# Two layers of stick-breaking and windowed sink attention with gated projections

A Trainium2 kernel in raw Bass, and a series of changes to it. Each change is traced through the code, then its result is given.

`layer_steps` builds one list, `STEPS`, and in each of the two layers every compute engine walks that list and runs the steps that concern it. The tensor engine projects three token chunks per weight tile into a two-bank ring using high and low parts of weights and activations, and it makes the attention scores, turns and outputs. The scalar engine copies, squares and applies the activation functions, the vector engine does the norms, scans, gating and adds, GpSimd and, for some rows, the vector engine make the low parts by subtraction, and SP moves weights, the swapped halves for rope and the spilled `X`. Several buffers share bytes: `P_late` and `SQ` lie at `x_base`, `P_early` lies over `mix`, and `dvT` and `vT` serve first the values and then the rope input. Semaphore counts, taken from tables computed over `STEPS`, order all of it.

## The inputs

The reference program's inputs, by name, type and shape:

~~~text
x: float32 [1, 1024, 1024]
meta_tokens: float32 [16, 1024]
norm_g: float32 [2, 1024]
w_in: float32 [2, 1024, 3328]
w_out: float32 [2, 1024, 1024]
sinks: float32 [2, 8]
final_norm_g: float32 [1024]
~~~

## The kernel

This version passes the check below. Parts that the changes do not touch are left out, as marked.

~~~python
from contextlib import ExitStack
import numpy as np
import concourse.bass as bass
from concourse import mybir
F32 = mybir.dt.float32
F32R = mybir.dt.float32r
ACT = mybir.ActivationFunctionType
ALU = mybir.AluOpType
AX = mybir.AxisListType
DEPTH, D, SEQ, META = 2, 1024, 1024, 16
L = META + SEQ
HD = 64
PAIRS = 4
KT = D // 128
BLOCKS = 1 + SEQ // 128
DIN = 3328
SCALE = HD ** -0.5
EPS = 1e-6
CHUNKS = [(0, 400), (400, 384), (784, 256)]
IN_TILES = DIN // 128
TILES = IN_TILES + KT
Z_RING, T_RING, PT_RING, O_RING = 2, 2, 5, 2
P_RING, P_SLOT = 3, 688
REST_RING = 3
def q_start(b):
    return 0 if b == 0 else META + 128 * (b - 1)
def n_queries(b):
    return META if b == 0 else 128
def chunk_of(token):
    return max(c for c in range(3) if CHUNKS[c][0] <= token)
def key_segments(b):
    nk = META + 128 * b
    n = -(-nk // 512)
    step = -(-nk // (8 * n)) * 8
    cuts = list(range(0, nk, step)) + [nk]
    return [(cuts[i], cuts[i + 1]) for i in reversed(range(len(cuts) - 1))]
def tile_order():
    order = []
    for p in range(PAIRS):
        v, q, k, g = ("v", p, 1024 + 128 * p), ("q", p, 128 * p), ("k", p, 512 + 128 * p), ("g", p, 1536 + 128 * p)
        order += [v, g, q, k] if p == 0 else [v, q, k, g]
    order += [("sv", 0, 2688), ("sk", 0, 2560)]
    for kind, s in (("sq", 0), ("sq", 1), ("sg", 0), ("sg", 1), ("sq", 2), ("sq", 3), ("sg", 2), ("sg", 3)):
        order.append((kind, s, (2048 if kind == "sq" else 2816) + 64 * s))
    return order
ORDER = tile_order()
TILE_OF = {(kind, p): j for j, (kind, p, _) in enumerate(ORDER)}
WEIGHT = dict(Z=1.0, T=0.6, R=0.0, AV=0.6, AV_rest=0.15, SZ=0.7, SD=0.0, ST=0.4, SAV=1.0, gate=0.0, split=0.0)
OUT_ORDER = [4, 5, 6, 7, 2, 3, 0, 1]
EARLY_OUTS = {(0, 0): ("SAV", 14), (1, 0): ("SAV", 16)}
META_UNIT = 8
UNITS = [(hp, r) for hp in range(2) for r in (0, META_UNIT, 1, 2, 3, 4, 5, 6, 7)]
HALF = len(UNITS) // 2
def unit_chunk(r):
    return 0 if r == META_UNIT else chunk_of(META + 128 * r)
def units_until(hp, c):
    return 1 + max(n for n, (h, r) in enumerate(UNITS) if h == hp and unit_chunk(r) == c)
def rope_tile(kind, s):
    return 0 if kind == "sk" else 1 + s
def layer_steps():
    def proj(kind, p):
        j = TILE_OF[kind, p]
        return [[("proj", j, c)] for c in range(2)] + [[("proj", j, 2)] + ([("split_w", j + 2)] if j + 2 < TILES else [])]
    def sb_unit(p):
        v, q, k, g = (proj(kind, p) for kind in "vqkg")
        v[2].append(("shift_v", p))
        q[0].append(("turn_v", p, 0))
        q[1] += [("turn_v", p, 1), ("turn_v", p, 2)]
        if p == 0:
            start = [("norm", 1, 0), ("high", 1, 0), ("low", 1, 0)] + v[0] + [("norm", 2, 0)] + g[0]
            start += [("high", 2, 0), ("low", 2, 0)]
            return [start, v[1] + g[1], v[2] + g[2]] + q + k
        return v + q + k + g
# ... lines 74 to 82 left out
    def swa_fill():
# ... lines 84 to 88 left out
        return delayed(tasks)
    def lagged(turn, value):
        for step in value:
            waiting.append(step)
        return turn + [waiting.pop(0) for _ in range(len(waiting) - len(value))]
    def sb_attention(p):
        scores = [[("Z", p, b, i) for i in range(len(key_segments(b)))] for b in range(BLOCKS)]
        out = scores[0] + scores[1]
        for b in range(BLOCKS):
            values = []
            if b == 0:
                values.append(lagged([], [("AV_rest", p, b)]))
            for n in range(-(-b // 4)):
                tiles = tuple(range(4 * n, min(4 * n + 4, b)))
                turns = [("T", p, b, 0, tiles), ("T", p, b, 1, tiles)]
                done = [("AV", p, b, tiles, n == 0)] + ([("AV_rest", p, b)] if 4 * n + 4 >= b else [])
                values += [turns[:1], turns[1:] + lagged([], done)]
            ahead = scores[b + 1] if 1 <= b and b + 1 < BLOCKS else []
            out.append(("R", p, b))
            for i, part in enumerate(values):
                out += ahead[-(-i * len(ahead) // len(values)):-(-(i + 1) * len(ahead) // len(values))] + part
        return [(WEIGHT[step[0]], step) for step in out]
    def swa_attention(first, last):
        out = []
        for n in range(first, last):
            out += [("ST", n, part) for part in (("main", "meta") if UNITS[n][1] != META_UNIT else ("meta",))]
            if n + 2 < len(UNITS):
                out.append(("SZ", n + 2))
            out += lagged([], [("SAV", n)])
            if n + 1 < len(UNITS):
                out.append(("SD", n + 1))
        return [(WEIGHT[step[0]], step) for step in out]
    def merge(weighted, fill, lead, pace=1.0):
        total, at, n, out = sum(w for w, _ in weighted), 0.0, 0, []
        for w, step in weighted:
            out.append(step)
            at += w
            while n < len(fill) and (n + lead) * total <= at * len(fill) * pace:
                out += fill[n]
                n += 1
        for rest in fill[n:]:
            out += rest
        return out
    waiting = []
    flat = lambda tasks: [step for task in tasks for step in task]
    steps = [("split_w", 0), ("split_w", 1)] + flat(sb_unit(0))
    window = swa_fill()
    for p in range(PAIRS):
        fill = sb_unit(p + 1) if p + 1 < PAIRS else window[:12]
        steps += merge(sb_attention(p), fill, 0.5)
    steps += [("SZ", 0)] + window[12] + lagged([], []) + window[13] + [("SZ", 1), ("SD", 0)] + flat(window[14:18])
    steps += merge(swa_attention(0, HALF), window[18:24], 0.3, 1.2)
    late = merge(swa_attention(HALF, len(UNITS)), window[24:], 0.5, 1.5) + lagged([], [])
    for n, (hp, r) in enumerate(UNITS):
        c = unit_chunk(r)
        if hp == 1 and n + 1 == units_until(1, c):
            at = max(late.index(("SAV", n)), late.index(("proj", TILE_OF["sg", 3], c))) + 1
            late[at:at] = [("gate", c), ("split", c, 2)]
    for c in range(3):
        at = late.index(("proj", TILE_OF["sg", 3], c)) + 1
        late[at:at] = [("split", c, 0), ("split", c, 1)]
    for (i, c), before in EARLY_OUTS.items():
        late.insert(late.index(before), ("proj", IN_TILES + i, c))
    steps += late
    first_outs = [(0, 0), (1, 0), (0, 1), (1, 1), (0, 2), (1, 2)]
    outs = first_outs + [(i, c) for i in range(2, KT - 2) for c in range(3)] + [(i, c) for c in range(3) for i in (KT - 2, KT - 1)]
    waiting_sum = []
    for i, c in outs:
        j = IN_TILES + i
        steps += ([("proj", j, c)] if (i, c) not in EARLY_OUTS else []) + [("add", i, c), ("square", i, c)]
        waiting_sum.append(("sum", i, c))
        keep = 0 if i == KT - 1 else 1
        while len(waiting_sum) > keep:
            step = waiting_sum.pop(0)
            steps += [step] if step[1] else []
        if c == 2 and j + 2 < TILES:
            steps.append(("split_w", j + 2))
        if (i, c) == (KT - 2, 1):
            steps += [("norm", 0, 1), ("high", 0, 1)]
        if (i, c) == (KT - 1, 1):
            steps.append(("low", 0, 1))
    return steps
STEPS = layer_steps()
def ring_uses():
# ... lines 173 to 229 left out
LAST_BLOCK = [max(b for b in range(BLOCKS) if q_start(b) < a + width) for a, width in CHUNKS]
LAST_TURN = {}
for step_ in STEPS:
    if step_[0] == "T":
        LAST_TURN[step_[1] * BLOCKS + step_[2]] = TURN_AT[step_]
    if step_[0] == "ST":
        LAST_TURN[PAIRS * BLOCKS + step_[1]] = TURN_AT[step_]
SCANS = sum(len(key_segments(b)) for b in range(BLOCKS))
def scans_until(p, b):
    return Z_AT["Z", p, b, len(key_segments(b)) - 1] // 2 + 1
def tile_start(t):
    return 128 * t - META if t else 0
def rest_of(b):
    if b == 0:
        return slice(0, META), slice(0, META), 0, META
    return slice(96, 128), slice(96, 128), 128 * b - META, 32
SPLITS = [step for step in STEPS if step[0] == "split"]
def split_count(c, part, parts):
    at = SPLITS.index(("split", c, part))
    return sum(step[2] in parts for step in SPLITS[:at + 1])
def value_slot(c):
    return 25 if c == 0 else c - 1 if c <= 8 else c + 9
def keys_of(r, u):
    c = 2 * r + u
    if r == META_UNIT or c == 0:
        return 0, META if c else META + 64, 0 if c else 64
    return 80 * (c - 1) + META, 144, 0
OUT_BY_ACT = 4
OUT_COPIES = [(i + 1 + min(i + 1, OUT_BY_ACT), max(0, i + 1 - OUT_BY_ACT)) for i in range(BLOCKS - 1)]
V_META = 25
SPLIT_ROWS = [slice(0, 4), slice(4, 6), slice(6, 8)]
DVE_LINKS = 2 * 3 * (1 + PAIRS) + 5 * len(UNITS) - 2 + PAIRS * BLOCKS
def landed(j):
    return sum(16 * (3 if i >= IN_TILES else 2 if ORDER[i][0] in ("sq", "sg") else 1) for i in range(j % 2, j + 1, 2))
class Tally:
    def __init__(self, sem, per_layer, before=0):
        self.sem, self.per_layer, self.before = sem, per_layer, before
    def at(self, l, k):
        return l * self.per_layer + (self.before + k)
class Chain:
    def __init__(self, eng, sem, per_layer):
        self.eng, self.sem, self.per_layer, self.k, self.l = eng, sem, per_layer, 0, 0
    def link(self, ins):
        ins.then_inc(self.sem, 1)
        self.k += 1
        self.eng.wait_ge(self.sem, self.l * self.per_layer + self.k)
def build(nc, x, meta, params, w_in, w_out, ident_d, rope_d, stick_d, out, h_spill):
    with ExitStack() as ctx:
        def sb(name, shape, dt=F32):
            return ctx.enter_context(nc.sbuf_tensor(name, shape, dt))
        def sem(name):
            return ctx.enter_context(nc.semaphore(name))
        def sb_at(name, shape, offset, dt=F32):
            return nc.alloc_sbuf_tensor_at(name, shape, dt, offset=offset)
        ROW = 4 * L
# ... lines 285 to 290 left out
        UH, UL = sb("UH", [128, KT, L], F32R), sb("UL", [128, KT, L], F32R)
        w_raw = sb("w_raw", [128, 2, KT, 128])
        WH, WL = sb("WH", [128, 2, KT, 128], F32R), sb("WL", [128, 2, KT, 128], F32R)
# ... lines 294 to 296 left out
        PT = sb("PT", [128, PT_RING, 512])
# ... lines 298 to 307 left out
        SQ = sb_at("SQ", [128, 4, 2 * L], x_base, F32R)
        SKH, SKL = sb_at("SKH", [128, 16, 80], kv_base, F32R), sb_at("SKL", [128, 16, 80], kv_base + 5120, F32R)
        kv_stage = sb_at("kv_stage", [128, 2, 1280], kv_base)
        P_early, P_late = sb_at("P_early", [128, 2 * L], mix_base + 6 * ROW), sb_at("P_late", [128, 2 * L], x_base)
        psum = ctx.enter_context(nc.psum_tensor("psum", [128, 8, 512], F32))
# ... lines 313 to 373 left out
        def weights(p, b, h):
            return X[:, 4 + 2 * ((p * BLOCKS + b) % 2) + h, :]
        def window_weights(n):
            at = P_SLOT * (n % P_RING)
            return (P_late if UNITS[n][0] else P_early)[0:unit_rows(n), at:at + 576].rearrange("q (s k) -> q s k", k=144)
        def window_bands(n, gap):
            first = window_weights(n)[:, :, 0:64]
            return bass.AP(first.tensor, first.offset, [list(first.ap[0]), [144, 4], [64 + gap, 2], [1, 64]])
        def window_metas(n):
            at = P_SLOT * (n % P_RING) + 576
            first = (P_late if UNITS[n][0] else P_early)[0:unit_rows(n), at:at + META]
            return bass.AP(first.tensor, first.offset, [list(first.ap[0]), [64, unit_columns(n)[0]], [32, 2], [1, META]])
        def unit_rows(n):
            return 32 if UNITS[n][1] == META_UNIT else 128
        def unit_columns(n):
            return (1, META) if UNITS[n][1] == META_UNIT else (2, 144)
# ... lines 390 to 393 left out
        def unit_numbers(n, i):
            return small[0:unit_rows(n), n % P_RING, 4 * i:4 * i + 4]
        def by_unit(numbers, n):
            return numbers.rearrange("q (g u) -> q g u", u=2)[:, :, 0:unit_columns(n)[0]]
        def raw_of(c):
            return dvT[:, chunk_uses(c)]
        def swapped_of(c):
            return vT[:, 1 + CHUNKS[c][0]:1 + CHUNKS[c][0] + CHUNKS[c][1]]
        def roped(c, e, low):
            first, count = 6 * c, CHUNKS[c][1] // 64
            meta_in = raw_of(0)[:, 0:META]
# ... lines 405 to 415 left out
        def chunk_uses(c):
            return slice(CHUNKS[c][0], CHUNKS[c][0] + CHUNKS[c][1])
# ... lines 418 to 426 left out
        def staged_out(i):
            return w_raw[:, i, :, :].rearrange("p k n -> p (k n)") if i < 2 else X[:, i, 0:D]
        def out_bank(i, half):
            return banks[(0, 4, 6)[i % 3] + half]
        block = ctx.enter_context(nc.Block())
        @block.sync
        def _(sp):
            sp.dma_start(ident[:], ident_d).then_inc(ident_in, 16)
            for b in range(BLOCKS):
                sp.dma_start(staged_in(b), x[128 * (b - 1):128 * b, :] if b else meta).then_inc(x_in[b], 16)
            for l in range(DEPTH):
                def load(j):
                    sp.wait_ge(wl_made.sem, wl_made.at(l, j - 1))
                    for to, source in w_parts(l, j):
                        sp.dma_start(to, source).then_inc(w_landed[j % 2].sem, 16)
                def spill(i):
                    sp.wait_ge(h_ready.sem, h_ready.at(l, H_AT[i, 2] - KT * 3))
                    t = OUT_ORDER[i]
                    sp.dma_start(h_spill[:, t, :], X[:, t, :]).then_inc(spilled.sem, 16)
                for j in range(2):
                    load(j)
                for i in range(KT):
                    spill(i)
                def swap(e, c):
                    sp.wait_ge(raw_in.sem, raw_in.at(l, 3 * e + c + 1))
                    if e == 0:
                        sp.wait_ge(turned.sem, turned.at(l, TURN_AT["turn_sv", 4] + 1))
                    for a in range(0, 128, HD // 2):
                        other = a ^ (HD // 2)
                        sp.dma_start(swapped_of(c)[a:a + HD // 2, :], raw_of(c)[other:other + HD // 2, :])\
                            .then_inc(raw_swapped[c].sem, 16)
                for j in range(2, IN_TILES + 2):
                    load(j)
                    if ORDER[j - 2][0] in ("sk", "sq"):
                        for c in range(3):
                            swap(rope_tile(*ORDER[j - 2][:2]), c)
                sp.wait_ge(spilled.sem, spilled.at(l, 16 * KT))
                for i, t in enumerate(OUT_ORDER):
                    if i == 0:
                        sp.wait_ge(z_full.sem, z_full.at(l, n["z"]))
                    elif i == 4:
                        sp.wait_ge(gated.sem, gated.at(l, 3))
                    elif i == 6:
                        sp.wait_ge(turned.sem, turned.at(l, n["turn"]))
                    sp.dma_start(X[:, t, :], h_spill[:, t, :]).then_inc(h_back[t].sem, 16)
                for j in range(IN_TILES + 2, TILES):
                    load(j)
            for i in range(BLOCKS - 1):
                sp.wait_ge(out_ready_a, OUT_COPIES[i][0])
                if OUT_COPIES[i][1]:
                    sp.wait_ge(out_ready_v, OUT_COPIES[i][1])
                sp.dma_start(out[128 * i:128 * (i + 1), :], staged_out(i)).then_inc(out_stored, 16)
            sp.wait_ge(out_stored, 16 * (BLOCKS - 1))
        @block.tensor
        def _(pe):
            def norm(l, c, ahead):
                pe.wait_ge(summed.sem, summed.at(l, SUM_AT[KT - 1, c] + (ahead - 1) * len(SUM_AT)))
                if c == 2:
                    pe.wait_ge(refined.sem, refined.at(l, 2))
                pe.matmul(z_bank[:, c % 2, 0:CHUNKS[c][1]], ones[:], dvT[:, chunk_uses(c)],
                          start=True, stop=True).then_inc(norm_full.sem, 1)
            pe.wait_ge(ident_in, 16)
            for b in range(BLOCKS):
# ... lines 490 to 503 left out
            for l in range(DEPTH):
                def proj_slot(use):
                    if use >= 2:
                        name, k = PROJ_READ[use - 2]
                        pe.wait_ge(readers[name].sem, readers[name].at(l, k))
                    else:
                        pe.wait_ge(h_ready.sem, h_ready.at(l, 0))
                    return proj_bank[use % 2]
                def turn_slot(use):
# ... lines 513 to 515 left out
                    return t_bank[use % T_RING]
                def project(step):
                    _, j, c = step
                    if c == 0:
                        pe.wait_ge(wh_made.sem, wh_made.at(l, j + 1))
                    if j == 0:
                        pe.wait_ge(ul_made_v.sem, ul_made_v.at(l, c + 1))
                        pe.wait_ge(ul_made_g.sem, ul_made_g.at(l, c + 1))
                        pe.wait_ge(uh_made.sem, uh_made.at(l, 2 * (c + 1)))
                    bank = proj_slot(PROJ_AT[step])
                    width = CHUNKS[c][1]
                    if j == IN_TILES:
                        pe.wait_ge(ml_made_g.sem, ml_made_g.at(l, split_count(c, 0, (0,))))
                        pe.wait_ge(ml_made_v.sem, ml_made_v.at(l, split_count(c, 2, (1, 2))))
                    for k in range(KT):
                        for u in (UH, UL):
                            pe.matmul(bank[:, 0:width], WH[:, j % 2, k, :], u[:, k, chunk_uses(c)],
                                      start=(k == 0 and u is UH), stop=False)
                        if k == 0 and c == 0 and j:
                            pe.wait_ge(wl_made.sem, wl_made.at(l, j + 1))
                        if c or j:
                            ins = pe.matmul(bank[:, 0:width], WL[:, j % 2, k, :], UH[:, k, chunk_uses(c)],
                                            start=False, stop=(k == KT - 1))
                    if c == j == 0:
                        pe.wait_ge(wl_made.sem, wl_made.at(l, 1))
                        for k in range(KT):
                            ins = pe.matmul(bank[:, 0:width], WL[:, 0, k, :], UH[:, k, chunk_uses(0)],
                                            start=False, stop=(k == KT - 1))
                    ins.then_inc(proj_full.sem, 1)
                def turn_v(step):
                    _, p, part = step
# ... lines 547 to 567 left out
                def stick_scores(step):
# ... lines 569 to 574 left out
                    QK = stick_qk[p % 2]
# ... lines 576 to 619 left out
                def window_scores(step):
                    n_unit = step[1]
                    (hp, r), use = UNITS[n_unit], Z_AT[step]
                    pe.wait_ge(rope_low_made.sem, rope_low_made.at(l, 3 * (2 + 2 * hp) + unit_chunk(r) + 1))
                    for g in range(2):
                        pe.wait_ge(z_read.sem, z_read.at(l, use + g - Z_RING + 1))
# ... lines 626 to 637 left out
                def window_turn(step):
# ... lines 639 to 646 left out
                    else:
                        at = P_SLOT * (n_unit % P_RING) + 576
                        P = (P_late if UNITS[n_unit][0] else P_early)[0:rows, :]
# ... lines 650 to 712 left out
        def _(act):
# ... lines 714 to 744 left out
            for l in range(DEPTH):
                def square(step):
                    _, i, c = step
                    if i == c == 0:
                        act.wait_ge(ml_made_g.sem, ml_made_g.at(l, 3))
                        act.wait_ge(ml_made_v.sem, ml_made_v.at(l, 6))
                        act.dma_start(par[:], params[l + 1:l + 2, :, :].rearrange("a p n -> p (a n)"))\
                            .then_inc(par_in.sem, 16)
                    act.wait_ge(h_ready.sem, h_ready.at(l, H_AT[i, c]))
                    t = OUT_ORDER[i]
                    act.activation(mix[:, t, chunk_uses(c)], X[:, t, chunk_uses(c)], ACT.Square).then_inc(squared.sem, 1)
                def project(step):
                    _, j, c = step
                    if j >= IN_TILES:
                        return
                    kind, p, _ = ORDER[j]
                    use, width = PROJ_AT[step], CHUNKS[c][1]
                    src = proj_bank[use % 2][:, 0:width]
                    act.wait_ge(proj_full.sem, proj_full.at(l, use + 1))
                    if kind == "v":
                        if c == 0 and p > 0:
                            act.wait_ge(v_shifted.sem, v_shifted.at(l, 2 * p))
                        ins = act.activation(vT[:, 1 + CHUNKS[c][0]:1 + CHUNKS[c][0] + width], src, ACT.Copy)
                        ins.then_inc(v_in.sem, 1)
                    elif kind == "q":
                        if j == 1:
                            act.wait_ge(spilled.sem, spilled.at(l, 16 * KT))
                        elif p >= 2:
                            act.wait_ge(z_full.sem, z_full.at(l, Z_AT["Z", p - 1, 0, 0]))
                        act.activation(stick_qk[p % 2][:, 0, chunk_uses(c)], src, ACT.Copy).then_inc(qh_made.sem, 1)
                    elif kind == "k":
                        if p == 0:
                            act.wait_ge(spilled.sem, spilled.at(l, 16 * KT))
                        elif p >= 2:
                            act.wait_ge(z_full.sem, z_full.at(l, Z_AT["Z", p - 1, 0, 0]))
                        act.activation(stick_qk[p % 2][:, 2, chunk_uses(c)], src, ACT.Copy).then_inc(kh_made.sem, 1)
                    elif kind == "g":
                        ins = act.activation(mix[:, p, chunk_uses(c)], src, ACT.Sigmoid)
                        ins.then_inc(g_act.sem, 1)
                        return
                    elif kind == "sg":
                        if c == 0:
                            act.wait_ge(z_full.sem, z_full.at(l, Z_AT["SZ", 0 if p < 2 else HALF] + 1))
                        gate = mix[:, PAIRS + p, chunk_uses(c)] if p < 2 else X[:, p, chunk_uses(c)]
                        ins = act.activation(gate, src, ACT.Tanh, scale=0.5)
                        ins.then_inc(g_act.sem, 1)
                        return
                    elif kind == "sv":
                        act.wait_ge(v_shifted.sem, v_shifted.at(l, 2 * PAIRS))
                        ins = act.activation(vT[:, 1 + CHUNKS[c][0]:1 + CHUNKS[c][0] + width], src, ACT.Copy, scale=0.5)
                        ins.then_inc(sv_in.sem, 1)
                    elif kind in ("sk", "sq"):
                        e = rope_tile(kind, p)
                        if e == 0:
                            act.wait_ge(turned.sem, turned.at(l, TURN_AT["turn_v", PAIRS - 1, 2] + 1))
                        else:
                            act.wait_ge(rope_low_made.sem, rope_low_made.at(l, 3 * (e - 1) + c + 1))
                        act.activation(raw_of(c), src, ACT.Copy).then_inc(raw_in.sem, 1)
                def rope_high(step):
                    _, e, c = step
# ... lines 805 to 865 left out
                def window_scores(step):
# ... lines 867 to 873 left out
                    for g in range(2):
# ... lines 875 to 879 left out
                        ins.then_inc(z_read.sem, 1)
                def split(step):
                    _, c, part = step
                    act.wait_ge(proj_full.sem, proj_full.at(l, PROJ_AT["proj", IN_TILES - 1, c] + 1))
                    if part == 0:
                        act.wait_ge(o_done.sem, o_done.at(l, PAIRS * BLOCKS))
                    elif part == 1:
                        act.wait_ge(o_done.sem, o_done.at(l, PAIRS * BLOCKS + units_until(0, c)))
                    else:
                        act.wait_ge(gated.sem, gated.at(l, c + 1))
# ... lines 890 to 930 left out
        def _(dve):
# ... lines 932 to 939 left out
            def norm(l, c, ahead):
                width = CHUNKS[c][1]
                if c == 0:
                    dve.wait_ge(par_in.sem, par_in.at(l, 16 + 16 * ahead))
                    dve.tensor_scalar(nsink[:], par[:, 8:16], -1.0, None, ALU.mult).then_inc(refined.sem, 1)
                dve.wait_ge(rooted.sem, rooted.at(l, c + 1 + 3 * ahead))
                total = z_bank[:, c % 2, 0:width]
                r, t, y = PT[:, 0, 0:width], PT[:, 1, 0:width], PT[:, 2, 0:width]
                k = 1 + 3 * c + refined.per_layer * ahead
                dve.scalar_tensor_tensor(out=t, in0=total, scalar=D * EPS, in1=r, op0=ALU.add, op1=ALU.mult)\
                    .then_inc(refined.sem, 1)
                dve.wait_ge(refined.sem, refined.at(l, k + 1))
                dve.scalar_tensor_tensor(out=t, in0=t, scalar=-0.5 * D ** 0.5, in1=r, op0=ALU.mult, op1=ALU.mult)\
                    .then_inc(refined.sem, 1)
                dve.wait_ge(refined.sem, refined.at(l, k + 2))
                dve.scalar_tensor_tensor(out=y, in0=t, scalar=1.5 * D ** 0.5, in1=r, op0=ALU.add, op1=ALU.mult)\
                    .then_inc(refined.sem, 1)
                dve.wait_ge(refined.sem, refined.at(l, k + 3))
                for k in range(KT):
                    dve.scalar_tensor_tensor(out=mix[:, k, chunk_uses(c)], in0=X[:, k, chunk_uses(c)],
                                             scalar=par[:, k:k + 1], in1=y, op0=ALU.mult, op1=ALU.mult)\
                        .then_inc(u_scaled.sem, 1)
            def low(l, c, ahead):
                dve.wait_ge(uh_made.sem, uh_made.at(l, 2 * (c + 1) + 6 * ahead))
                dve.wait_ge(u_scaled.sem, u_scaled.at(l, KT * (c + 1 + 3 * ahead)))
                dve.tensor_tensor(UL[:, 4:8, chunk_uses(c)], mix[:, 4:8, chunk_uses(c)],
                                  UH[:, 4:8, chunk_uses(c)].bitcast(F32), ALU.subtract).then_inc(ul_made_v.sem, 1)
# ... lines 967 to 986 left out
            dve.wait_ge(in_copied_v, BLOCKS)
            dve.memset(small[0:1, 0, 0:1], 0.0).then_inc(h_ready.sem, KT * 3)
            sum_input(2)
            for l in range(DEPTH):
# ... lines 991 to 993 left out
                def split_w(j):
                    dve.wait_ge(w_landed[j % 2].sem, w_landed[j % 2].at(l, landed(j)))
                    if j >= 2:
                        dve.wait_ge(proj_full.sem, proj_full.at(l, PROJ_AT["proj", j - 2, 2] + 1))
                    dve.wait_ge(wl_made.sem, wl_made.at(l, j - 1))
                    dve.tensor_copy(WH[:, j % 2, :, :], w_raw[:, j % 2, :, :]).then_inc(wh_made.sem, 1)
                def sum_squares(step):
                    _, i, c = step
                    dve.wait_ge(squared.sem, squared.at(l, H_AT[i, c]))
                    if i == 1:
                        before = mix[:, OUT_ORDER[0], chunk_uses(c)]
                    else:
                        before = dvT[:, chunk_uses(c)]
                        dve.wait_ge(summed.sem, summed.at(l, SUM_AT[i - 1, c]))
                    dve.tensor_tensor(dvT[:, chunk_uses(c)], before, mix[:, OUT_ORDER[i], chunk_uses(c)], ALU.add)\
                        .then_inc(summed.sem, 1)
                def add_out(step):
                    _, i, c = step
                    use, t = PROJ_AT["proj", IN_TILES + i, c], OUT_ORDER[i]
                    dve.wait_ge(proj_full.sem, proj_full.at(l, use + 1))
                    dve.wait_ge(h_back[t].sem, h_back[t].at(l, 16))
                    dve.tensor_tensor(X[:, t, chunk_uses(c)], proj_bank[use % 2][:, 0:CHUNKS[c][1]], X[:, t, chunk_uses(c)],
                                      ALU.add).then_inc(h_ready.sem, 1)
                def project(step):
                    _, j, c = step
                    if j >= IN_TILES:
                        return
                    use, width = PROJ_AT[step], CHUNKS[c][1]
                    src = proj_bank[use % 2][:, 0:width]
                    kind, p, _ = ORDER[j]
                    if kind in ("q", "k"):
                        made, done, high = (qh_made, q_in, 0) if kind == "q" else (kh_made, k_in, 2)
                        dve.wait_ge(made.sem, made.at(l, 3 * p + c + 1))
                        QK = stick_qk[p % 2]
                        dve.tensor_tensor(QK[:, high + 1, chunk_uses(c)], src, QK[:, high, chunk_uses(c)].bitcast(F32),
                                          ALU.subtract).then_inc(done.sem, 1)
                    elif kind in ("g", "sg"):
                        dve.wait_ge(g_act.sem, g_act.at(l, 3 * (p if kind == "g" else PAIRS + p) + c + 1))
                        if kind == "g":
                            gate = mix[:, p, chunk_uses(c)]
                        else:
                            gate = mix[:, PAIRS + p, chunk_uses(c)] if p < 2 else X[:, p, chunk_uses(c)]
                        if kind == "g":
                            ins = dve.tensor_tensor(gate, src, gate, ALU.mult)
                        else:
                            ins = dve.scalar_tensor_tensor(out=gate, in0=gate, scalar=1.0, in1=src,
                                                           op0=ALU.add, op1=ALU.mult)
                        ins.then_inc(g_in.sem, 1)
                def shift_v(p):
                    dve.wait_ge(v_in.sem, v_in.at(l, 3 * p + 3))
                    if p:
                        dve.wait_ge(turned.sem, turned.at(l, TURN_AT["turn_v", p - 1, 2] + 1))
                    if p >= 2:
                        dve.wait_ge(o_done.sem, o_done.at(l, (p - 1) * BLOCKS))
                    dve.tensor_copy(v_end[:, p % 2, 1:BLOCKS], vT[:, tile_start(1):tile_start(BLOCKS - 1) + 1:128])\
                        .then_inc(v_shifted.sem, 1)
                    dve.tensor_tensor(dvT[:, :], vT[:, 0:L], vT[:, 1:L + 1], ALU.subtract).then_inc(v_shifted.sem, 1)
                def rope_add(step):
                    _, e, c = step
                    dve.wait_ge(raw_swapped[c].sem, raw_swapped[c].at(l, 64 * (e + 1)))
                    dve.wait_ge(raw_in.sem, raw_in.at(l, 3 * e + c + 1))
                    link(dve.tensor_tensor(swapped_of(c), swapped_of(c), sinT[:, chunk_uses(c)], ALU.mult))
                    link(dve.tensor_tensor(raw_of(c), raw_of(c), cosT[:, chunk_uses(c)], ALU.mult))
                    dve.tensor_tensor(raw_of(c), raw_of(c), swapped_of(c), ALU.add).then_inc(rope_added.sem, 1)
                def stick_scan(step):
                    _, p, b, i = step
# ... lines 1060 to 1062 left out
                    for h in range(2):
                        dve.wait_ge(z_read.sem, z_read.at(l, use + h + 1))
                        P = weights(p, b, h)
# ... lines 1066 to 1074 left out
                def stick_rest(step):
# ... lines 1076 to 1083 left out
                    if g >= REST_RING:
                        before = divmod(g - REST_RING, BLOCKS)
                        dve.wait_ge(av_done.sem, av_done.at(l, AV_AT[("AV_rest",) + before] + 1))
                    dve.transpose(rest_T[0:32, g % REST_RING, :], square.rearrange("q h k -> q (h k)"))\
                        .then_inc(rest_turned.sem, 1)
                def stick_out(step):
# ... lines 1090 to 1097 left out
                    dve.scalar_tensor_tensor(out=gated, in0=o, scalar=v_end[:, p % 2, b:b + 1], in1=gated,
                                             op0=ALU.add, op1=ALU.mult).then_inc(o_done.sem, 1)
                def window_peak(step):
                    n_unit = step[1]
# ... lines 1102 to 1111 left out
                    link(dve.scalar_tensor_tensor(out=low, in0=peak, scalar=-SCALE, in1=unit_sink(n_unit),
                                                  op0=ALU.mult, op1=ALU.min))
                    dve.tensor_tensor(diff, low, unit_sink(n_unit), ALU.subtract).then_inc(peaked.sem, 1)
                def window_weigh(step):
                    n_unit = step[1]
                    nq, (units, w) = unit_rows(n_unit), unit_columns(n_unit)
                    sink, total, whole, share = (by_unit(unit_numbers(n_unit, i), n_unit) for i in (2, 3, 4, 5))
                    dve.wait_ge(sink_exp.sem, sink_exp.at(l, n_unit + 1))
                    dve.wait_ge(z_read.sem, z_read.at(l, Z_AT["SZ", n_unit] + 2))
                    link(dve.tensor_tensor(whole, sink, total, ALU.add))
                    link(dve.reciprocal(share, whole))
# ... lines 1123 to 1131 left out
                def window_out(step):
                    n_unit = step[1]
                    (hp, r), g = UNITS[n_unit], PAIRS * BLOCKS + n_unit
                    dve.wait_ge(av_done.sem, av_done.at(l, AV_AT[step] + 1))
                    if hp == 0:
                        dve.wait_ge(g_in.sem, g_in.at(l, 3 * (PAIRS + 1) + unit_chunk(r) + 1))
                    rows = slice(PAIRS + 2 * hp, PAIRS + 2 * hp + 2)
                    if r == META_UNIT:
                        o, to = o_bank[g % O_RING][:, 0:32].rearrange("p (j t) -> p j t", j=2), mix[:, rows, 0:META]
                    else:
                        a = META + 128 * r
                        o = o_bank[g % O_RING][:, 0:256].rearrange("p (u j t) -> p j u t", u=2, j=2)
                        to = mix[:, rows, a:a + 128].rearrange("p j (u t) -> p j u t", u=2)
                    if hp:
                        dve.tensor_copy(to, o).then_inc(o_done.sem, 1)
                    else:
                        dve.tensor_tensor(to, o, to, ALU.mult).then_inc(o_done.sem, 1)
                def gate_window(c):
                    dve.wait_ge(g_in.sem, g_in.at(l, 3 * (PAIRS + 3) + c + 1))
                    dve.wait_ge(o_done.sem, o_done.at(l, PAIRS * BLOCKS + units_until(1, c)))
                    o = mix[:, 6:8, chunk_uses(c)]
                    dve.tensor_tensor(o, o, X[:, 2:4, chunk_uses(c)], ALU.mult).then_inc(gated.sem, 1)
                def split_low(step):
                    _, c, part = step
                    dve.wait_ge(mh_made.sem, mh_made.at(l, split_count(c, part, (0, 1, 2))))
                    rows = SPLIT_ROWS[part]
                    dve.tensor_tensor(UL[:, rows, chunk_uses(c)], mix[:, rows, chunk_uses(c)],
                                      UH[:, rows, chunk_uses(c)].bitcast(F32), ALU.subtract).then_inc(ml_made_v.sem, 1)
                for step in STEPS:
                    kind = step[0]
                    if kind == "split_w":
                        split_w(step[1])
                    elif kind == "norm":
                        norm(l, step[1], step[2])
                    elif kind == "low":
                        low(l, step[1], step[2])
                    elif kind == "sum":
                        sum_squares(step)
                    elif kind == "proj":
                        project(step)
                    elif kind == "shift_v":
                        shift_v(step[1])
                    elif kind == "add":
                        add_out(step)
                    elif kind == "rope_add":
                        rope_add(step)
                    elif kind == "Z":
                        stick_scan(step)
                    elif kind == "R":
                        stick_rest(step)
                    elif kind == "AV_rest":
                        stick_out(step)
                    elif kind == "SZ":
                        window_peak(step)
                    elif kind == "SD":
                        window_weigh(step)
                    elif kind == "SAV":
                        window_out(step)
                    elif kind == "gate":
                        gate_window(step[1])
                    elif kind == "split" and step[2]:
                        split_low(step)
                assert chain.k == DVE_LINKS, f"dve links {chain.k}"
            norm(DEPTH, 1, 0)
            norm(DEPTH, 2, 0)
            dve.wait_ge(u_scaled.sem, u_scaled.at(DEPTH, 3 * KT))
            for i in range(OUT_BY_ACT, BLOCKS - 1):
                dve.wait_ge(out_turned, 2 * i + 2)
                dve.tensor_copy(staged_out(i)[:, 512:1024], out_bank(i, 1)[:, :]).then_inc(out_ready_v, 1)
        @block.gpsimd
        def _(pool):
            pool.memset(small[:, 1, 0:1], 0.0).then_inc(wl_made.sem, 2)
            def low(l, c, ahead):
                pool.wait_ge(uh_made.sem, uh_made.at(l, 2 * c + 1 + 6 * ahead))
                pool.wait_ge(u_scaled.sem, u_scaled.at(l, KT * (c + 3 * ahead) + 4))
                pool.tensor_tensor(UL[:, 0:4, chunk_uses(c)], mix[:, 0:4, chunk_uses(c)],
                                   UH[:, 0:4, chunk_uses(c)].bitcast(F32), ALU.subtract).then_inc(ul_made_g.sem, 1)
            low(0, 0, 0)
            for l in range(DEPTH):
                for step in STEPS:
                    if step[0] == "low":
                        low(l, step[1], step[2])
                    elif step[0] == "split" and step[2] == 0:
                        c = step[1]
                        pool.wait_ge(mh_made.sem, mh_made.at(l, split_count(c, 0, (0, 1, 2))))
                        pool.tensor_tensor(UL[:, 0:4, chunk_uses(c)], mix[:, 0:4, chunk_uses(c)],
                                           UH[:, 0:4, chunk_uses(c)].bitcast(F32), ALU.subtract).then_inc(ml_made_g.sem, 1)
                    elif step[0] == "rope_low":
                        _, e, c = step
                        pool.wait_ge(rope_high_made.sem, rope_high_made.at(l, 3 * e + c + 1))
                        for (source, to), (_, high) in zip(roped(c, e, 1), roped(c, e, 0)):
                            ins = pool.tensor_tensor(to, source, high.bitcast(F32), ALU.subtract)
                        ins.then_inc(rope_low_made.sem, 1)
                    elif step[0] == "split_w":
                        j = step[1]
                        pool.wait_ge(wh_made.sem, wh_made.at(l, j + 1))
                        pool.wait_ge(w_landed[j % 2].sem, w_landed[j % 2].at(l, landed(j)))
                        pool.tensor_tensor(WL[:, j % 2, :, :], w_raw[:, j % 2, :, :],
                                           WH[:, j % 2, :, :].bitcast(F32), ALU.subtract).then_inc(wl_made.sem, 1)
def kernel(x, meta_tokens, norm_g, w_in, w_out, sinks, final_norm_g):
    import concourse.bacc as bacc
# ... lines 1233 to 1236 left out
    rope_tables = np.stack([np.tile(np.cos(ang), (4, 1)), np.tile(np.concatenate([-np.sin(ang), np.sin(ang)]), (2, 1))]).astype(np.float32)
# ... lines 1238 to 1257 left out
    aps = [nc.dram_tensor("in_" + k, a.shape, F32, kind="ExternalInput").ap() for k, a in arrays.items()]
    out = nc.dram_tensor("out", (SEQ, D), F32, kind="ExternalOutput").ap()
    spill = nc.dram_tensor("h_spill", (128, KT, L), F32, kind="Internal").ap()
# ... lines 1261 to 1264 left out
~~~

## The check

Each version is built for the chip and then run in the instruction-level simulator with its race detector on. The run must end, and the outputs must be finite and agree with the reference within bounds. A version can fail by a data race (a PSUM bank conflict among them), a semaphore race, a deadlock, NaN or inf, wrong values, a read of memory that it has not written, or a refusal by the build. The simulator fills memory that was never written with NaN and refuses most reads of bytes that still belong to an earlier tile.

## Change 1, to the kernel above

This one passes the check and is taken as given; a later change starts from it.

~~~diff
--- before.py
+++ after.py
@@ -47,7 +47,6 @@
 TILE_OF = {(kind, p): j for j, (kind, p, _) in enumerate(ORDER)}
 WEIGHT = dict(Z=1.0, T=0.6, R=0.0, AV=0.6, AV_rest=0.15, SZ=0.7, SD=0.0, ST=0.4, SAV=1.0, gate=0.0, split=0.0)
 OUT_ORDER = [4, 5, 6, 7, 2, 3, 0, 1]
-EARLY_OUTS = {(0, 0): ("SAV", 14), (1, 0): ("SAV", 16)}
 META_UNIT = 8
 UNITS = [(hp, r) for hp in range(2) for r in (0, META_UNIT, 1, 2, 3, 4, 5, 6, 7)]
 HALF = len(UNITS) // 2
@@ -147,15 +146,12 @@
     for c in range(3):
         at = late.index(("proj", TILE_OF["sg", 3], c)) + 1
         late[at:at] = [("split", c, 0), ("split", c, 1)]
-    for (i, c), before in EARLY_OUTS.items():
-        late.insert(late.index(before), ("proj", IN_TILES + i, c))
     steps += late
-    first_outs = [(0, 0), (1, 0), (0, 1), (1, 1), (0, 2), (1, 2)]
-    outs = first_outs + [(i, c) for i in range(2, KT - 2) for c in range(3)] + [(i, c) for c in range(3) for i in (KT - 2, KT - 1)]
+    outs = [(i, c) for i in range(KT - 2) for c in range(3)] + [(i, c) for c in range(3) for i in (KT - 2, KT - 1)]
     waiting_sum = []
     for i, c in outs:
         j = IN_TILES + i
-        steps += ([("proj", j, c)] if (i, c) not in EARLY_OUTS else []) + [("add", i, c), ("square", i, c)]
+        steps += [("proj", j, c), ("square", i, c)]
         waiting_sum.append(("sum", i, c))
         keep = 0 if i == KT - 1 else 1
         while len(waiting_sum) > keep:
@@ -1007,19 +1003,17 @@
                         dve.wait_ge(summed.sem, summed.at(l, SUM_AT[i - 1, c]))
                     dve.tensor_tensor(dvT[:, chunk_uses(c)], before, mix[:, OUT_ORDER[i], chunk_uses(c)], ALU.add)\
                         .then_inc(summed.sem, 1)
-                def add_out(step):
-                    _, i, c = step
-                    use, t = PROJ_AT["proj", IN_TILES + i, c], OUT_ORDER[i]
-                    dve.wait_ge(proj_full.sem, proj_full.at(l, use + 1))
-                    dve.wait_ge(h_back[t].sem, h_back[t].at(l, 16))
-                    dve.tensor_tensor(X[:, t, chunk_uses(c)], proj_bank[use % 2][:, 0:CHUNKS[c][1]], X[:, t, chunk_uses(c)],
-                                      ALU.add).then_inc(h_ready.sem, 1)
                 def project(step):
                     _, j, c = step
-                    if j >= IN_TILES:
-                        return
                     use, width = PROJ_AT[step], CHUNKS[c][1]
                     src = proj_bank[use % 2][:, 0:width]
+                    if j >= IN_TILES:
+                        t = OUT_ORDER[j - IN_TILES]
+                        dve.wait_ge(proj_full.sem, proj_full.at(l, use + 1))
+                        dve.wait_ge(h_back[t].sem, h_back[t].at(l, 16))
+                        dve.tensor_tensor(X[:, t, chunk_uses(c)], src, X[:, t, chunk_uses(c)], ALU.add)\
+                            .then_inc(h_ready.sem, 1)
+                        return
                     kind, p, _ = ORDER[j]
                     if kind in ("q", "k"):
                         made, done, high = (qh_made, q_in, 0) if kind == "q" else (kh_made, k_in, 2)
@@ -1171,8 +1165,6 @@
                         project(step)
                     elif kind == "shift_v":
                         shift_v(step[1])
-                    elif kind == "add":
-                        add_out(step)
                     elif kind == "rope_add":
                         rope_add(step)
                     elif kind == "Z":
~~~

## Change 2, to the kernel above

~~~diff
--- before.py
+++ after.py
@@ -137,7 +137,7 @@
         fill = sb_unit(p + 1) if p + 1 < PAIRS else window[:12]
         steps += merge(sb_attention(p), fill, 0.5)
     steps += [("SZ", 0)] + window[12] + lagged([], []) + window[13] + [("SZ", 1), ("SD", 0)] + flat(window[14:18])
-    steps += merge(swa_attention(0, HALF), window[18:24], 0.3, 1.2)
+    steps += merge(swa_attention(0, HALF), window[18:24], 0.3, 1.5)
     late = merge(swa_attention(HALF, len(UNITS)), window[24:], 0.5, 1.5) + lagged([], [])
     for n, (hp, r) in enumerate(UNITS):
         c = unit_chunk(r)
~~~

The change raises the pace of the merge over the first half of the window units from 1.2 to 1.5, so that `window[18:24]` is issued earlier among the attention steps. Two things are to be checked: whether each `rope_low_made` count that `window_scores` awaits comes from steps issued ahead of it, and whether `dvT` and `vT` are free when the earlier projections write `raw_of(c)` and `swapped_of(c)`.

The slice `window[18:24]` is six tasks. The first half of `swa_attention` weighs 21.1: 6.8 for "ST", 6.3 for "SZ" and 8.0 for "SAV" 0 to 7. `merge` places task n once the weight reaches (n + 0.3) * 21.1 / (6 * pace). At 1.2 the last task follows ("SAV", 5); at 1.5 it follows ("SZ", 7). No task moves back, and the "SZ" steps keep their order. `window_scores` awaits 7 to 9 for units 0 to 8 and 13 for units 9 and 10. ("SZ", 9) comes at weight 17.6, behind all six tasks, so a "rope_low" that was ahead of an "SZ" stays ahead.

For an "sq" tile the scalar engine writes `raw_of(c)` only after `rope_low_made.at(l, 3 * (e - 1) + c + 1)`, the last rope stage of the preceding tile on that chunk. SP writes `swapped_of(c)` only after `raw_in` reaches 3e + c + 1, and `rope_add` awaits 64 * (e + 1), four DMAs of 16. The Trainium skill's page "DMA: Bandwidth & Descriptors" says that only the full count means landed data. These counts name tile and chunk, not a place in `STEPS`, so they hold where the tasks now stand.

Verdict: it passes the check.

Result: the version passed the check.

## Change 3, to the kernel above

~~~diff
--- before.py
+++ after.py
@@ -48,6 +48,7 @@
 WEIGHT = dict(Z=1.0, T=0.6, R=0.0, AV=0.6, AV_rest=0.15, SZ=0.7, SD=0.0, ST=0.4, SAV=1.0, gate=0.0, split=0.0)
 OUT_ORDER = [4, 5, 6, 7, 2, 3, 0, 1]
 EARLY_OUTS = {(0, 0): ("SAV", 14), (1, 0): ("SAV", 16)}
+PACE = 1.2, 1.25
 META_UNIT = 8
 UNITS = [(hp, r) for hp in range(2) for r in (0, META_UNIT, 1, 2, 3, 4, 5, 6, 7)]
 HALF = len(UNITS) // 2
@@ -111,12 +112,12 @@
     def swa_attention(first, last):
         out = []
         for n in range(first, last):
-            out += [("ST", n, part) for part in (("main", "meta") if UNITS[n][1] != META_UNIT else ("meta",))]
+            if n + 1 < len(UNITS):
+                out.append(("SD", n + 1))
             if n + 2 < len(UNITS):
                 out.append(("SZ", n + 2))
+            out += [("ST", n, part) for part in (("main", "meta") if UNITS[n][1] != META_UNIT else ("meta",))]
             out += lagged([], [("SAV", n)])
-            if n + 1 < len(UNITS):
-                out.append(("SD", n + 1))
         return [(WEIGHT[step[0]], step) for step in out]
     def merge(weighted, fill, lead, pace=1.0):
         total, at, n, out = sum(w for w, _ in weighted), 0.0, 0, []
@@ -137,16 +138,20 @@
         fill = sb_unit(p + 1) if p + 1 < PAIRS else window[:12]
         steps += merge(sb_attention(p), fill, 0.5)
     steps += [("SZ", 0)] + window[12] + lagged([], []) + window[13] + [("SZ", 1), ("SD", 0)] + flat(window[14:18])
-    steps += merge(swa_attention(0, HALF), window[18:24], 0.3, 1.2)
-    late = merge(swa_attention(HALF, len(UNITS)), window[24:], 0.5, 1.5) + lagged([], [])
-    for n, (hp, r) in enumerate(UNITS):
-        c = unit_chunk(r)
-        if hp == 1 and n + 1 == units_until(1, c):
-            at = max(late.index(("SAV", n)), late.index(("proj", TILE_OF["sg", 3], c))) + 1
-            late[at:at] = [("gate", c), ("split", c, 2)]
+    steps += merge(swa_attention(0, HALF), window[18:24], 0.3, PACE[0])
+    late = merge(swa_attention(HALF, len(UNITS)), window[24:], 0.3, PACE[1]) + lagged([], [])
+    def insert(steps_in, after, by):
+        at = max(late.index(step) for step in after) + 1
+        while by and at < len(late):
+            by -= late[at][0] in ("ST", "SZ", "SAV")
+            at += 1
+        late[at:at] = steps_in
     for c in range(3):
-        at = late.index(("proj", TILE_OF["sg", 3], c)) + 1
-        late[at:at] = [("split", c, 0), ("split", c, 1)]
+        done = ("proj", TILE_OF["sg", 3], c)
+        insert([("split", c, 0), ("split", c, 1)], [done], 0)
+        insert([("split_low", c, 0), ("split_low", c, 1)], [("split", c, 1)], 2)
+        insert([("gate", c), ("split", c, 2)], [("SAV", units_until(1, c) - 1), done], 0)
+        insert([("split_low", c, 2)], [("split", c, 2)], 2)
     for (i, c), before in EARLY_OUTS.items():
         late.insert(late.index(before), ("proj", IN_TILES + i, c))
     steps += late
@@ -244,9 +249,11 @@
         return slice(0, META), slice(0, META), 0, META
     return slice(96, 128), slice(96, 128), 128 * b - META, 32
 SPLITS = [step for step in STEPS if step[0] == "split"]
-def split_count(c, part, parts):
-    at = SPLITS.index(("split", c, part))
-    return sum(step[2] in parts for step in SPLITS[:at + 1])
+LOWS = [step for step in STEPS if step[0] == "split_low"]
+def split_count(c, part, parts, low=False):
+    listed = LOWS if low else SPLITS
+    at = listed.index(("split_low" if low else "split", c, part))
+    return sum(step[2] in parts for step in listed[:at + 1])
 def value_slot(c):
     return 25 if c == 0 else c - 1 if c <= 8 else c + 9
 def keys_of(r, u):
@@ -525,8 +532,8 @@
                     bank = proj_slot(PROJ_AT[step])
                     width = CHUNKS[c][1]
                     if j == IN_TILES:
-                        pe.wait_ge(ml_made_g.sem, ml_made_g.at(l, split_count(c, 0, (0,))))
-                        pe.wait_ge(ml_made_v.sem, ml_made_v.at(l, split_count(c, 2, (1, 2))))
+                        pe.wait_ge(ml_made_g.sem, ml_made_g.at(l, split_count(c, 0, (0,), True)))
+                        pe.wait_ge(ml_made_v.sem, ml_made_v.at(l, split_count(c, 2, (1, 2), True)))
                     for k in range(KT):
                         for u in (UH, UL):
                             pe.matmul(bank[:, 0:width], WH[:, j % 2, k, :], u[:, k, chunk_uses(c)],
@@ -1211,7 +1218,7 @@
                 for step in STEPS:
                     if step[0] == "low":
                         low(l, step[1], step[2])
-                    elif step[0] == "split" and step[2] == 0:
+                    elif step[0] == "split_low" and step[2] == 0:
                         c = step[1]
                         pool.wait_ge(mh_made.sem, mh_made.at(l, split_count(c, 0, (0, 1, 2))))
                         pool.tensor_tensor(UL[:, 0:4, chunk_uses(c)], mix[:, 0:4, chunk_uses(c)],
~~~

The change reorders the steps in `swa_attention`, retunes the late merge, and adds "split_low" steps that GpSimd's split and the tensor engine's `ml_made_g` and `ml_made_v` counts follow. Two things are to be checked: whether the `LOWS` count awaited on `ml_made_v` covers the `UL` rows that `split_low` writes at "split" steps, and whether each `P_RING` slot is released before the earlier `("SZ", n + 2)` refills it.

`units_until(1, c)` is 13, 16 and 18, so "gate" and `("split", c, 2)` stand directly behind ("SAV", 12), ("SAV", 15) and ("SAV", 17), with sg 3's chunk c merged ahead of them. The vector engine increments `ml_made_v` at "split" steps, in `SPLITS` order. `insert` puts each "split_low" two "ST", "SZ" or "SAV" steps behind its split, or at the end of `late`. A split ahead of ("split", c, 2) has that "SAV" in between, so its "split_low" is ahead of ("split_low", c, 2). The `LOWS` count is therefore at least the number of increments through ("split", c, 2), part 1 included, and `UL` rows 4 to 7 are written. For chunk 0 the counted "split_low" steps, and so their splits, precede ("SAV", 14), where the first early projection waits.

With `P_RING` = 3, ("SZ", n + 2) refills the slot of unit n - 1. A group is now SD n + 1, SZ n + 2, ST n, SAV n - 1. The turns of unit n - 1 sit in the group before, and `LAST_TURN` numbers them from `STEPS`. Units n and n + 1 hold the other two slots. ("SD", n + 1) needs `sink_exp` and `z_read` from ("SZ", n + 1), also one group earlier.

Verdict: it passes the check.

Result: the version passed the check.

## Change 4, on top of change 1

~~~diff
--- before.py
+++ after.py
@@ -136,7 +136,7 @@
         fill = sb_unit(p + 1) if p + 1 < PAIRS else window[:12]
         steps += merge(sb_attention(p), fill, 0.5)
     steps += [("SZ", 0)] + window[12] + lagged([], []) + window[13] + [("SZ", 1), ("SD", 0)] + flat(window[14:18])
-    steps += merge(swa_attention(0, HALF), window[18:24], 0.3, 1.2)
+    steps += merge(swa_attention(0, HALF), window[18:24], 0.3, 1.5)
     late = merge(swa_attention(HALF, len(UNITS)), window[24:], 0.5, 1.5) + lagged([], [])
     for n, (hp, r) in enumerate(UNITS):
         c = unit_chunk(r)
~~~

The change raises the pace of the merge over the first half of the window units from 1.2 to 1.5, in the version without early output projections. Two things are to be checked: whether every engine's waits on `rope_low_made` and `z_full` are met by steps that can run earlier in the new order, and whether `proj_slot` waits for the right reader in `PROJ_READ` before each `proj_bank` is rewritten.

The six tasks of `window[18:24]` fall due at (n + 0.3) * 21.1 / (6 * pace). At 1.5 they follow ("ST", 0, "meta"), "SAV" 0, 1 and 2, ("SZ", 6) and ("SZ", 7), each earlier than at 1.2. ("SZ", 9), the first to await `rope_low_made` at 13, stands at weight 17.6 behind all six. The tasks are the "sq" 2 and 3 projections, whose copies await `rope_low_made` at 7 to 12, counts made by rope tiles ahead of them in the same unchanged order. The `z_full` waits of "sg" name ("SZ", 0) and ("SZ", HALF); sg 2 and 3 are merged into the second half, while ("SZ", 9) is in the first. So no moved step awaits a window step that now lies behind it.

`proj_slot` takes bank `use % 2` and awaits the reader of `use - 2`. `swa_attention` holds no "proj" step and `merge` keeps the order of its fill, so the projections and the readers' increments follow one another as in the version it starts from. `PROJ_AT` and `PROJ_READ` name the same uses, and the reader of `use - 2` belongs to a projection two places earlier in each engine's list.

Verdict: it passes the check.

Result: the version passed the check.

## Change 5, on top of change 4

~~~diff
--- before.py
+++ after.py
@@ -117,12 +117,12 @@
             if n + 1 < len(UNITS):
                 out.append(("SD", n + 1))
         return [(WEIGHT[step[0]], step) for step in out]
-    def merge(weighted, fill, lead, pace=1.0):
+    def merge(weighted, fill, lead):
         total, at, n, out = sum(w for w, _ in weighted), 0.0, 0, []
         for w, step in weighted:
             out.append(step)
             at += w
-            while n < len(fill) and (n + lead) * total <= at * len(fill) * pace:
+            while n < len(fill) and (n + lead) * total <= at * len(fill):
                 out += fill[n]
                 n += 1
         for rest in fill[n:]:
@@ -136,8 +136,8 @@
         fill = sb_unit(p + 1) if p + 1 < PAIRS else window[:12]
         steps += merge(sb_attention(p), fill, 0.5)
     steps += [("SZ", 0)] + window[12] + lagged([], []) + window[13] + [("SZ", 1), ("SD", 0)] + flat(window[14:18])
-    steps += merge(swa_attention(0, HALF), window[18:24], 0.3, 1.5)
-    late = merge(swa_attention(HALF, len(UNITS)), window[24:], 0.5, 1.5) + lagged([], [])
+    steps += merge(swa_attention(0, HALF), window[18:24], 0.5)
+    late = merge(swa_attention(HALF, len(UNITS)), window[24:], 0.5) + lagged([], [])
     for n, (hp, r) in enumerate(UNITS):
         c = unit_chunk(r)
         if hp == 1 and n + 1 == units_until(1, c):
@@ -1192,7 +1192,7 @@
                 dve.tensor_copy(staged_out(i)[:, 512:1024], out_bank(i, 1)[:, :]).then_inc(out_ready_v, 1)
         @block.gpsimd
         def _(pool):
-            pool.memset(small[:, 1, 0:1], 0.0).then_inc(wl_made.sem, 2)
+            pool.memset(P_late[:, 0:1], 0.0).then_inc(wl_made.sem, 2)
             def low(l, c, ahead):
                 pool.wait_ge(uh_made.sem, uh_made.at(l, 2 * c + 1 + 6 * ahead))
                 pool.wait_ge(u_scaled.sem, u_scaled.at(l, KT * (c + 3 * ahead) + 4))
~~~

The change removes the `pace` argument of `merge`, uses a lead of 0.5 for both window merges, and points GpSimd's opening memset at `P_late[:, 0:1]` instead of `small`. Two things are to be checked: whether the bytes at `x_base` under `P_late[:, 0:1]` have no unordered access when that memset runs, and whether each `("SZ", n)` still follows the projections that its `rope_low_made` wait needs.

`P_late` is placed at `x_base`, and SP restores tiles 0 and 1 of `X` only after `turned.at(l, n["turn"])`, because those bytes serve as `P_late` until the last turn. `P_late[:, 0:1]` is therefore token 0 of `X` tile 0 in every partition. At the start SP loads each `staged_in(b)` with no wait, the tensor engine turns the blocks, and they are copied into `X` before layer 0; `dve.wait_ge(in_copied_v, BLOCKS)` counts copies of them. Block 0 is the meta block, tokens 0 to 15, so its copy writes that word.

GpSimd's memset is its first instruction, behind no wait, and its only signal is `wl_made`. The waits on `wl_made` in the printed lines stand in `load`, `split_w` and `project`, all behind the staging of the input. The memset and the meta copy write the same word of each partition unordered: a data race. If the memset landed second, the input would lose that value in every partition.

In the merge, a lead of 0.5 without pace makes the tasks due at 1.8 to 19.3. The race falls before any "SZ", so this order does not enter.

Verdict: it fails with a data race.

Result: the version failed with a data race.

~~~text
RaceCondition: Single-core race (core 0)
WRITE(X_49) without proper synchronization with prior op WRITE(P_late_58) which is Pool instruction #5, but this WRITE is only synchronized with Pool instructions through #4.
Prior Instruction I-15688 :  PL Memset out=[dt.float32@P_late_58_set:[[2080, 128], [1, 1]]] mode=Const constant=0  update:S[wl_made]+=2
Current Instruction I-10206 : ACT Activation wait:S[in_turned]>=1 out=[dt.float32@X_49_set:[[8320, 128], [1040, 4], [1, 16]]] in=[dt.float32@psum_set+2048:[[4096, 128], [1, 64]], 0, 1, 0] func=ActivationFunctionType.Copy  update:S[in_copied_a]++1
~~~

## Change 6, on top of change 3

~~~diff
--- before.py
+++ after.py
@@ -1196,7 +1196,7 @@
                         window_out(step)
                     elif kind == "gate":
                         gate_window(step[1])
-                    elif kind == "split" and step[2]:
+                    elif kind == "split_low" and step[2]:
                         split_low(step)
                 assert chain.k == DVE_LINKS, f"dve links {chain.k}"
             norm(DEPTH, 1, 0)
@@ -1218,7 +1218,7 @@
                 for step in STEPS:
                     if step[0] == "low":
                         low(l, step[1], step[2])
-                    elif step[0] == "split_low" and step[2] == 0:
+                    elif step[0] == "split" and step[2] == 0:
                         c = step[1]
                         pool.wait_ge(mh_made.sem, mh_made.at(l, split_count(c, 0, (0, 1, 2))))
                         pool.tensor_tensor(UL[:, 0:4, chunk_uses(c)], mix[:, 0:4, chunk_uses(c)],
~~~

The change runs the vector engine's `split_low` at the "split_low" steps and returns GpSimd's subtraction for part 0 to the "split" steps, with the tensor engine's counts still from `LOWS`. Two things are to be checked: whether the `ml_made_g` count from `LOWS` matches the chunk order in which GpSimd increments it, and whether the `ml_made_v` count from `LOWS` matches the order of the vector engine's increments.

GpSimd increments `ml_made_g` at the part 0 "split" steps. Each is inserted directly behind `("proj", TILE_OF["sg", 3], c)`, so the increments come for chunks 0, 1, 2. The three `LOWS` counts for part 0 are distinct numbers from 1 to 3, and the tensor engine awaits them in chunk order on one rising semaphore. By chunk c it has awaited at least c + 1, which covers that chunk's rows 0 to 3. GpSimd's own wait on `mh_made` still counts `SPLITS`, and the scalar engine's `split` first awaits `proj_full` of tile `IN_TILES - 1`, so no projection still reads the `UL` rows being replaced.

The vector engine runs `split_low` for parts 1 and 2 at the "split_low" steps, so the k-th `ml_made_v` increment is the k-th such entry of `LOWS`, the list that the awaited count uses. Part 1 follows sg 3's projection and part 2 follows ("SAV", 12), 15 or 17, so part 1 is listed first and both are covered. ("split_low", 0, 2) lies two counted steps behind ("SAV", 12), ahead of ("SAV", 14) and the early projection there. `square` awaits the full 3 and 6.

Verdict: it passes the check.

Result: the version passed the check.

## Change 7, on top of change 3

~~~diff
--- before.py
+++ after.py
@@ -1196,7 +1196,7 @@
                         window_out(step)
                     elif kind == "gate":
                         gate_window(step[1])
-                    elif kind == "split" and step[2]:
+                    elif kind == "split_low" and step[2]:
                         split_low(step)
                 assert chain.k == DVE_LINKS, f"dve links {chain.k}"
             norm(DEPTH, 1, 0)
~~~

The change makes the vector engine run `split_low` for parts 1 and 2 at the "split_low" steps instead of the "split" steps. Two things are to be checked: whether the `ml_made_v` increments now come in the order that the tensor engine's `LOWS` counts assume, and whether each `split_low` is reached before any vector step that depends on the early output projection waiting for it.

`LOWS` lists the "split_low" steps of `STEPS`, and the vector engine walks `STEPS` in order. It now increments `ml_made_v` at the entries with part 1 or 2; the Trainium skill's page "TensorE: Matmul & The Clock Gate" calls its queue strict FIFO. The tensor engine awaits `split_count(c, 2, (1, 2), True)`, the number of those entries through ("split_low", c, 2), so the awaited increment is that step's own. Part 1 is split behind sg 3's projection and part 2 behind ("SAV", 12), 15 or 17, so part 1's low comes first and rows 4 to 7 are written. Each low still awaits `mh_made` from a "split" earlier in the list.

The early projections are chunk 0, before ("SAV", 14) and ("SAV", 16). ("split", 0, 2) stands behind ("SAV", 12); two counted steps, ("SZ", 16) and ("ST", 14, "main"), put ("split_low", 0, 2) ahead of ("SAV", 13). The vector engine reaches it having passed `window_out` only through unit 12, whose scores and turns all precede the projection. It needs the scalar engine's split, which needs `gated` from "gate" 0, a step earlier. Chunks 1 and 2 project after `steps += late`, behind every low.

Verdict: it passes the check.

Result: the version passed the check.
